# A change to a kernel

A Trainium2 kernel in raw Bass. Each change is traced through the code before it is run; then its result is given, and at the end why.

## The inputs

From the reference program:

~~~python
D_MODEL = 1024
BATCH = 1
SEQ = 1024
DEPTH = 1
DEC_BATCH = 1
DEC_SEQ = 32
PAST_LEN = 2048
CHUNK = 64
HEAD_DIM = 64
N_HEADS_DN = 8
N_HEADS_SB = 8
DN_WIDTH = N_HEADS_DN * HEAD_DIM
SB_WIDTH = N_HEADS_SB * HEAD_DIM
MIX_WIDTH = DN_WIDTH + SB_WIDTH
CONV_K = 4
CONV_DIM = 3 * DN_WIDTH
D_FF = 4 * D_MODEL
PLE_DIM = 256
SB_QBLOCK = 128
SB_SCALE = HEAD_DIM ** -0.5
NORM_EPS = 1e-6
SB_OFFSET = CONV_DIM + DN_WIDTH + 2 * N_HEADS_DN
IN_SPLITS = (CONV_DIM, CONV_DIM + DN_WIDTH, CONV_DIM + DN_WIDTH + N_HEADS_DN, SB_OFFSET,
             SB_OFFSET + SB_WIDTH, SB_OFFSET + 2 * SB_WIDTH)
IN_DIM = SB_OFFSET + 3 * SB_WIDTH
kernel_name = "hybrid_deltanet_stickbreak_stream_step"
_drawn_inputs = setup_inputs
def setup_inputs(seed: int = 0) -> dict:
    key = jax.random.key(seed)
    ks = jax.random.split(key, 32)
    f32 = jnp.float32
    def nrm(k, shape, scale):
        return jax.random.normal(k, shape, f32) * scale
    def gain(k, shape):
        return 1.0 + 0.05 * jax.random.normal(k, shape, f32)
    dt = jnp.exp(jax.random.uniform(ks[20], (DEPTH, N_HEADS_DN), f32, math.log(1e-3), math.log(1e-1)))
    return {
        "x_prompt": nrm(ks[0], (BATCH, SEQ, D_MODEL), 1.0),
        "x_sample": nrm(ks[1], (DEC_BATCH, DEC_SEQ, D_MODEL), 1.0),
        "cache_conv": nrm(ks[2], (DEPTH, DEC_BATCH, CONV_K - 1, CONV_DIM), 1.0),
        "state_delta": nrm(ks[3], (DEPTH, DEC_BATCH, N_HEADS_DN, HEAD_DIM, HEAD_DIM), 0.3),
        "cache_k": nrm(ks[4], (DEPTH, DEC_BATCH, PAST_LEN, N_HEADS_SB, HEAD_DIM), 1.0),
        "cache_v": nrm(ks[5], (DEPTH, DEC_BATCH, PAST_LEN, N_HEADS_SB, HEAD_DIM), 1.0),
        "p_prompt": nrm(ks[6], (DEPTH, BATCH, SEQ, PLE_DIM), 1.0),
        "p_sample": nrm(ks[7], (DEPTH, DEC_BATCH, DEC_SEQ, PLE_DIM), 1.0),
        "g_mix": gain(ks[8], (DEPTH, D_MODEL)),
        "w_in": nrm(ks[9], (DEPTH, D_MODEL, IN_DIM), D_MODEL ** -0.5),
        "conv_w": nrm(ks[10], (DEPTH, CONV_K, CONV_DIM), CONV_K ** -0.5),
        "a_log": jnp.log(jax.random.uniform(ks[11], (DEPTH, N_HEADS_DN), f32, 1.0, 16.0)),
        "dt_bias": dt + jnp.log(-jnp.expm1(-dt)),
        "g_out_dn": gain(ks[12], (DEPTH, HEAD_DIM)),
        "g_q_sb": gain(ks[13], (DEPTH, HEAD_DIM)),
        "g_k_sb": gain(ks[14], (DEPTH, HEAD_DIM)),
        "w_out": nrm(ks[15], (DEPTH, MIX_WIDTH, D_MODEL), MIX_WIDTH ** -0.5),
        "g_mlp": gain(ks[16], (DEPTH, D_MODEL)),
        "w_up": nrm(ks[17], (DEPTH, D_MODEL, D_FF), D_MODEL ** -0.5),
        "w_down": nrm(ks[18], (DEPTH, D_FF, D_MODEL), D_FF ** -0.5),
        "g_ple": gain(ks[19], (DEPTH, D_MODEL)),
        "w_ple_gate": nrm(ks[21], (DEPTH, D_MODEL, D_MODEL), D_MODEL ** -0.5),
        "w_ple_proj": nrm(ks[22], (DEPTH, PLE_DIM, D_MODEL), PLE_DIM ** -0.5),
    }
def setup_inputs(seed=0):
    import zlib
    import numpy as np
    out = dict(_drawn_inputs(seed))
    spreads = {}
    factors = {'g_out_dn': 3.507, 'g_q_sb': 5.949, 'g_ple': 29.689}
    for name, (base, spread) in spreads.items():
        noise = np.random.default_rng([zlib.crc32(name.encode()), seed]).standard_normal(out[name].shape)
        drawn = base * np.exp(spread * noise) if base else spread * noise
        out[name] = jnp.asarray(drawn.astype(out[name].dtype))
    for name, factor in factors.items():
        out[name] = (out[name] * factor).astype(out[name].dtype)
    return out
~~~

## The kernel

This version passes the check below. Parts that the changes do not touch are left out, as marked.

~~~python
from contextlib import ExitStack
import concourse.bass as bass
from concourse import mybir
F32 = mybir.dt.float32
F32R = mybir.dt.float32r
ALU = mybir.AluOpType
ACT = mybir.ActivationFunctionType
AX = mybir.AxisListType
P = 128
EPS = 1e-6
class Chain:
    def __init__(self, eng, sem):
        self.eng, self.sem, self.count, self.offset = eng, sem, 0, 0
# ... lines 14 to 17 left out
    def wait(self):
        self.eng.wait_ge(self.sem, self.count + self.offset)
    def link(self, instruction):
        self.mark(instruction)
        self.wait()
    def enter(self, i, per):
        self.start, self.per, self.offset = self.count, per, i * per
    def leave(self, trips):
        assert self.count - self.start == self.per, (self.count - self.start, self.per)
        self.count = self.start + self.per * trips
        self.offset = 0
def trunk_step(nc, x_prompt, x_sample, cache_conv, state_delta, cache_k, cache_v, p_prompt, p_sample, g_mix,
# ... lines 30 to 33 left out
    TP, TS = x_prompt.shape[1], x_sample.shape[1]
    T = TP + TS
    H, HD = a_log.shape[1], g_out_dn.shape[1]
    W = H * HD
# ... lines 38 to 41 left out
    KT = D // P
    NT = TP // P
    CH = T // 3
    WT = W // P
# ... lines 46 to 48 left out
    tile_rows = [P] * NT + [TS]
    NTT = len(tile_rows)
# ... lines 51 to 68 left out
    with ExitStack() as ctx:
        def sb(name, shape, dt=F32):
            return ctx.enter_context(nc.sbuf_tensor(name, shape, dt))
        def sem(name):
            return ctx.enter_context(nc.semaphore(name))
        act_hi = sb("act_hi", [P, KT, T], F32R)
        act_lo = sb("act_lo", [P, KT, T], F32R)
# ... lines 76 to 78 left out
        ident = sb("ident", [P, P])
        ones = sb("ones", [P, P])
        halves = sb("halves", [P, P])
        tri = sb("tri", [P, P])
        tri8 = sb("tri8", [P, P])
        neg_strict = sb("neg_strict", [P, P])
# ... lines 85 to 91 stand in the diff
        gates = sb("gates", [P, NTT, 2 * H])
        glog = sb("glog", [P, NTT, H])
        beta = sb("beta", [P, NTT, H])
        small = sb("small", [P, 64])
        heads_g = sb("heads_g", [P, 3, HD])
        dn_par = sb("dn_par", [P, 2, H])
        AW = 11776
        area = sb("area", [P, AW])
# ... lines 100 to 103 left out
        psum = ctx.enter_context(nc.psum_tensor("psum", [P, 8, 512], F32))
        def bank(b):
            return psum[:, b, :]
# ... lines 107 to 114 left out
        ab_split = sem("ab_split")
# ... lines 116 to 135 left out
        v_stored = sem("v_stored")
        z_silu = sem("z_silu")
# ... lines 138 to 143 stand in the diff
        dense_free = sem("dense_free")
        added = sem("added")
# ... lines 146 to 154 left out
        q_staged = sem("q_staged")
# ... lines 156 to 160 left out
        o_ready = sem("o_ready")
# ... lines 162 to 177 left out
        so_split = sem("so_split")
        c_loaded = sem("c_loaded")
        z_loaded = sem("z_loaded")
        gu_made = sem("gu_made")
        gc_ready = sem("gc_ready")
        eg_made = sem("eg_made")
# ... lines 184 to 189 stand in the diff
        sd2_made = sem("sd2_made")
        cn_made = sem("cn_made")
# ... lines 192 to 200 left out
        at_made = sem("at_made")
        qt_made = sem("qt_made")
        qg_made = sem("qg_made")
        m_ready = sem("m_ready")
        m_made = sem("m_made")
        t_ready = sem("t_ready")
        x_ready = sem("x_ready")
        t_made = sem("t_made")
        x_made = sem("x_made")
# ... lines 210 to 244 left out
        def carve(base, at, *shape):
            n = 1
            for d in shape:
                n *= d
            flat = base[:, at:at + n]
            if len(shape) == 1:
                return flat
            names = "abcd"[:len(shape)]
            return flat.rearrange(f"p ({' '.join(names)}) -> p {' '.join(names)}",
                                  **dict(zip(names, shape)))
# ... lines 255 to 262 left out
        tok0 = NTT * W
# ... lines 264 to 266 left out
        qk_buf = carve(area, tok0 + W, 2, HC)
        z_buf = carve(area, tok0 + 3 * W, 2, HC)
        XB = T + 6
        YB = T + 3
# ... lines 271 to 276 stand in the diff
        sp_e = carve(area, tok0 + 2 * NTT * H, NTT, H)
        tails_out = carve(area, tok0 + 4 * NTT * H, P)[0:72, :]
        ab_raw = sb("ab_raw", [P, KT, 2 * H])
        ab_hi = sb("ab_hi", [P, KT, 2 * H], F32R)
        ab_lo = sb("ab_lo", [P, KT, 2 * H], F32R)
# ... lines 282 to 300 left out
        d_gu = carve(area, 2560, H, P)
# ... lines 302 to 304 left out
        d_m = carve(area, 6144, H, P)
        d_t = carve(area, 7168, H, P)
        d_x = carve(area2, 2048, 2, H, P)
        d_at = carve(area, 8192, 2, H, P)
# ... lines 309 to 322 left out
        def place_of(h):
            return 4 * (h % 2) + h // 2
# ... lines 325 to 328 left out
        def value_banks(n):
            return psum[0:n, 6:8, 0:4 * HD].rearrange("p u (k d) -> p u k d", k=WT)
        def head_banks(b, rows, n):
            return psum[0:rows, b:b + 2, :].rearrange("p a (h t) -> p (a h) t", h=4)[:, :, 0:n]
# ... lines 333 to 339 stand in the diff
            return 2 * (LEVELS - 2) * c + 2 * (l - 1) + g + 1
        h_t = carve(area, 0, KT, T)
        wide = carve(area, KT * T, 3, T)
        xr_in = carve(area2, 0, 3, D)
        sg_buf = carve(area, KT * T, 2, 512)
        y_buf = carve(area, KT * T + 1024, 2, 512)
# ... lines 346 to 359 left out
        UNITS = 2 * NT
# ... lines 361 to 364 left out
        def _(sp):
# ... lines 366 to 375 left out
            for t, rows in enumerate(tile_rows):
# ... lines 377 to 379 left out
                if t == 2:
                    sp.dma_start(ab_raw[:], win[:, :, CD + W:SBCOL]).then_inc(ab_loaded, 16)
# ... lines 382 to 473 left out
        def _(pool):
# ... lines 475 to 485 left out
            own.wait()
            def keep(m, op, base, pattern, mult, fill=0.0):
                own.mark(pool.affine_select(out=m, in_=m, compare_op=op, fill=fill, base=base,
                                            pattern=pattern, channel_multiplier=mult))
            keep(ident[:], ALU.not_equal, 0, [[-1, P]], 1, 1.0)
            keep(tri[:], ALU.is_ge, 0, [[1, P]], -1)
            keep(tri8[:], ALU.is_ge, 0, [[1, P]], -1)
            keep(neg_strict[:], ALU.is_gt, 0, [[1, P]], -1)
            keep(below[:], ALU.is_gt, 0, [[-1, P]], 1)
# ... lines 495 to 501 stand in the diff
                keep(v, ALU.is_ge, -b, [[-2 * b, P // (2 * b)], [0, 2 * b]], 1)
                own.wait()
                keep(v, ALU.is_gt, 2 * b, [[2 * b, P // (2 * b)], [0, 2 * b]], -1)
                own.wait()
                keep(v, ALU.is_gt, b, [[0, P // (2 * b)], [-1, 2 * b]], 0)
            for j in range(4):
                own.wait()
                rows = below_s[TS * j:TS * (j + 1), 0, :]
                keep(rows, ALU.is_gt, 0, [[-1, TS]], 1)
            own.wait()
            own.mark(pool.tensor_scalar(below_s[:, 1, :], below_s[:, 0, :], -1.0, 1.0, ALU.mult, ALU.add))
            own.wait()
# ... lines 514 to 517 left out
            pool.tensor_tensor(ab_lo[:], ab_raw[:], ab_hi[:].bitcast(F32), ALU.subtract).then_inc(ab_split, 1)
            def split(turn, slot, used, count, hi=None, lo=None):
                hi = w_hi[:, slot, :] if hi is None else hi
                lo = w_lo[:, slot, :] if lo is None else lo
# ... lines 522 to 525 left out
                own.wait()
# ... lines 527 to 548 left out
            own.wait()
            pool.sem_inc(s_staged, 1)
            with pool.Fori(0, WT) as i:
                for j in range(UNITS):
                    u, t = j % 2, j // 2
                    pool.wait_ge(scores_ready, 1 + earlier(i, j, 2))
                    pool.wait_ge(q_staged, 1 + UNITS * i + j)
# ... lines 556 to 562 stand in the diff
                pool.wait_ge(dt_made, c + 1)
                own.link(tt(at, dt, b, ALU.mult))
                tt(at, at, neg_strict[0:n, 0:n].unsqueeze(1).to_broadcast([n, H, n]), ALU.mult).then_inc(dts_made, 1)
                pool.wait_ge(dts_made, c + 1)
                tt(qt, dt, tri8[0:n, 0:n].unsqueeze(1).to_broadcast([n, H, n]), ALU.mult).then_inc(dtq_made, 1)
                pool.wait_ge(dtq_made, c + 1)
                pool.wait_ge(cn_made, c + 1)
                eg = d_eg.rearrange("p (u k) t -> p u k t", u=2)
# ... lines 571 to 576 stand in the diff
                    s = NT % 2
                    pool.wait_ge(s_loaded, 16)
                el = d_el[:, s, :].rearrange("p (u k) -> p u k", u=2).unsqueeze(3)
# ... lines 580 to 595 stand in the diff
                own.enter(i, 4)
                for u in range(2):
                    split(i + 8, u, dense_ready, 4 * i + 2 * u + 10)
                own.leave(2)
# ... lines 600 to 610 left out
        def _(act):
# ... lines 612 to 615 left out
            act.activation(params[:], bank(7)[:, 0:100], ACT.Copy).then_inc(par_done, 1)
# ... lines 617 to 624 left out
            for t, rows in enumerate(tile_rows):
# ... lines 626 to 628 left out
                act.activation(act_hi[:, :, P * t:P * t + rows], token_banks(2 * (t % 2), rows),
                               ACT.Copy).then_inc(x_hi, 1)
            def place(y):
# ... lines 632 to 634 left out
                act.activation((q_t, k_t)[part][:, HT * h:HT * (h + 1), P * t:P * t + rows],
                               bank(2 + y % 2)[:, 0:HC].rearrange("p (k t) -> p k t", k=HT)[:, :, 0:rows],
                               ACT.Copy).then_inc(qk_placed, 1)
# ... lines 638 to 658 left out
            for y in range(2 * HALF, 3 * HALF):
                t, rows, c = y % NTT, tile_rows[y % NTT], HC * (y // NTT % 2)
                act.wait_ge(tok_ready, y + 1)
                act.activation(v_tok[0:rows, t, c:c + HC], bank(y % 2)[0:rows, 0:HC], ACT.Copy).then_inc(tok_free, 1)
# ... lines 663 to 665 left out
            for n in range(HALF):
# ... lines 667 to 671 left out
                act.wait_ge(z_made, n + 1)
                act.sem_inc(tok_free, 1)
# ... lines 674 to 679 stand in the diff
                for u in range(2):
                    own.mark(act.activation(into[:, 0:NT, a, u, :], both[:, 0:NT, a, :, u], ACT.Copy))
                    own.mark(act.activation(into[0:TS, NT, a, u, :], both[0:TS, NT, a, :, u], ACT.Copy))
            own.wait()
# ... lines 684 to 689 left out
            with act.Fori(0, 3) as i:
                own.enter(i, 8)
                for j in range(4):
                    m = 4 * i + j
                    act.wait_ge(dense_ready, m + 1)
                    own.wait()
# ... lines 696 to 703 left out
                    act.activation(x3[:, TP + 3:TP + 6].unsqueeze(2), hist[:, :, bass.ds(m, 1)], ACT.Copy).then_inc(xb_ready, 1)
# ... lines 705 to 712 left out
                    act.dma_start(dst[:, TP:T], cb[:, 0, TP + 3:T + 3]).then_inc(cs_stored, 16)
                own.leave(3)
            own.wait()
            act.sem_inc(tails_made, 1)
            act.wait_ge(tails_t, 1)
            act.activation(tails_out, bank(7)[0:72, 0:P], ACT.Copy).then_inc(tails_c, 1)
# ... lines 719 to 751 left out
            for g in range(2):
# ... lines 753 to 762 left out
                for n in range(5):
                    act.wait_ge(s_turned, 5 * g + n + 1)
                    rows, w = (P, 512) if n < 4 else (TS, P)
                    act.activation(at_buf[0:rows, n % 2, 0:w], bank(4 + n % 2)[0:rows, 0:w],
                                   ACT.Copy).then_inc(s_placed, 1)
                act.wait_ge(so_ready, g + 1)
                act.activation(o_buf[:, g, 0:HD], bank(7)[:, 0:HD], ACT.Copy).then_inc(so_copied, 1)
            act.wait_ge(so_split, 2)
            def prepare(c, s, n, first=False):
# ... lines 772 to 780 left out
                act.activation(d_el[:, s, :].unsqueeze(2), d_eg[:, :, n - 1:n], ACT.Copy).then_inc(el_made, 1)
# ... lines 782 to 789 left out
                act.activation(d_v[0:n, s, :], bank(7)[0:n, :], ACT.Copy).then_inc(kv_placed, 1)
            def output(c, n):
# ... lines 792 to 795 left out
                act.activation(small[0:n, 8:16], small[0:n, 0:8], ACT.Sqrt, scale=1.0 / HD,
                               bias=eps[0:n, :]).then_inc(osd_made, 1)
# ... lines 798 to 811 stand in the diff
            for t, rows in enumerate(tile_rows):
                act.wait_ge(xr_turned, t + 1)
                act.activation(h_t[:, :, P * t:P * t + rows], token_banks(2 * (t % 2), rows),
                               ACT.Copy).then_inc(h_placed, 1)
            def norm_squares(n, tiles):
# ... lines 817 to 824 left out
                for k in range(KT):
                    act.wait_ge(ntmp, KT * n + k + 1)
                    act.activation(act_hi[:, k, :], wide[:, k % 2, :], ACT.Copy).then_inc(nhi, 1)
# ... lines 828 to 839 left out
            for t, rows in enumerate(tile_rows):
                act.wait_ge(p_turned, t + 1)
                act.activation(hid_hi[:, 0:2, P * t:P * t + rows],
                               bank(6 + t % 2)[:, 0:256].rearrange("p (k t) -> p k t", k=2)[:, :, 0:rows],
                               ACT.Copy).then_inc(p_hi, 1)
# ... lines 845 to 851 left out
        def _(dve):
# ... lines 853 to 909 left out
            with dve.Fori(0, 3) as i:
                own.enter(i, 12)
                for j in range(4):
# ... lines 913 to 917 left out
                    for tap in range(4):
# ... lines 919 to 924 left out
                        else:
                            dve.scalar_tensor_tensor(out=yb, in0=x3[:, tap:tap + YB], scalar=w, in1=yb,
                                                     op0=ALU.mult, op1=ALU.add).then_inc(y_ready, 1)
# ... lines 928 to 937 left out
            with dve.Fori(0, WT) as i:
                own.enter(i, 3 * UNITS + 2 * NT)
                for j in range(UNITS):
                    u, w = j % 2, P * (j // 2 + 1)
                    keep, sig = keep_buf[:, u, :], sig_buf[:, u, :]
                    dve.wait_ge(sig_made, 1 + UNITS * i + j + 1)
# ... lines 944 to 947 left out
                    dve.tensor_tensor(sig[:, 0:w - 1], sig[:, 0:w - 1], keep[:, 1:w], ALU.mult).then_inc(att_made, 1)
# ... lines 949 to 953 left out
            for g in range(2):
# ... lines 955 to 959 left out
                dve.tensor_tensor(sig_s[:, 0:SW - 1], sig_s[:, 0:SW - 1], keep_s[:, 1:SW],
                                  ALU.mult).then_inc(s_att, 1)
                dve.wait_ge(so_turned, g + 1)
                src = psum[:, 5:7, 64:64 + TS]
                dst = act_hi[:, WT + 2 * g:WT + 2 * g + 2, TP:T]
                own.link(dve.tensor_copy(dst, src))
                dve.tensor_tensor(act_lo[:, WT + 2 * g:WT + 2 * g + 2, TP:T], src, dst.bitcast(F32),
# ... lines 967 to 976 stand in the diff
                   ALU.subtract).then_inc(t0_made, 1)
            def unit_norms(c, n):
# ... lines 979 to 981 left out
                tt(d_cn[:, :, 0:n], d_c[:, 0:KT, 0:n], rs, ALU.mult).then_inc(cn_made, 1)
            def decayed_queries(c, s, n):
                dve.wait_ge(cn_made, c + 1)
                for u in range(2):
                    rows = slice(HD * u, HD * (u + 1))
                    dve.scalar_tensor_tensor(out=d_qg[rows, s, :, 0:n], in0=d_cn[rows, 0:WT, 0:n], scalar=HD ** -0.5,
                                             in1=d_eg[rows, 4 * u:4 * u + 4, 0:n], op0=ALU.mult,
                                             op1=ALU.mult).then_inc(qg_made, 1)
            def decayed_keys(c, s, n):
# ... lines 991 to 993 left out
                tt(heads(d_kd[:, s], n), heads(bank(6), n), per_head(last, n, HD), ALU.mult).then_inc(kd_made, 1)
            def key_matrix(c, s, n):
                dve.wait_ge(g_ready, c + 1)
                dve.wait_ge(dts_made, c + 1)
                at = d_at[0:n, s, :, 0:n]
                tt(at, head_banks(4, n, n), at, ALU.mult).then_inc(at_made, 1)
            def query_matrix(c, s, n):
                dve.wait_ge(qk_ready, c + 1)
                dve.wait_ge(dtq_made, c + 1)
                qt = d_qt[0:n, s, :, 0:n]
                tt(qt, head_banks(6, n, n), qt, ALU.mult).then_inc(qt_made, 1)
            def rest_of_values(c, s, n):
                dve.wait_ge(ks_ready, c + 1)
                dve.wait_ge(kv_placed, c + 1)
                tt(heads(d_r, n), heads(d_v[:, s], n), value_banks(n), ALU.subtract).then_inc(r_made, 1)
            def new_values(c, n):
                dve.wait_ge(vn_ready, c + 1)
                b = per_head(beta[0:n, bass.ds(c, 1), :].rearrange("p o h -> p (o h)"), n, HD)
                tt(heads(d_vn, n), heads(bank(5), n), b, ALU.mult).then_inc(vn_made, 1)
            def new_state(c):
                dve.wait_ge(ds_ready, c + 1)
                dve.wait_ge(sdec_made, c + 1)
                tt(d_s, bank(5)[:, 0:4 * HD].rearrange("p (k e) -> p k e", k=WT), d_sd, ALU.add).then_inc(s_new, 1)
            def output_squares(c, n):
                dve.wait_ge(osq_made, c + 1)
                dve.tensor_reduce(small[0:n, 0:8], d_oq[0:n, :].rearrange("p (h d) -> p h d", h=H), AX.X,
                                  ALU.add).then_inc(ored_made, 1)
            def normed_output(c, n):
# ... lines 1022 to 1025 left out
                tt(d_on[0:n, :], d_on[0:n, :], d_z[0:n, :], ALU.mult).then_inc(on_made, 1)
            def split_output(c, n):
# ... lines 1028 to 1030 left out
                tt(act_lo[:, 0:WT, cols], src, act_hi[:, 0:WT, cols].bitcast(F32), ALU.subtract).then_inc(mix_split, 1)
            def mask(c, l, n):
                for g in range(2):
                    dve.wait_ge(m_ready, step_of(c, l, g))
# ... lines 1035 to 1056 stand in the diff
                        new_values(c - 1, P)
                    if scanned and l == 2:
                        output_squares(c - 1, P)
                    if prepared and l == 4:
# ... lines 1061 to 1071 stand in the diff
                        normed_output(c - 1, P)
                    if scanned and l == 3:
                        split_output(c - 1, P)
                    if prepared and l == 3:
                        decay_differences(c + 1, prepared)
                    if prepared and l == 4:
# ... lines 1078 to 1084 stand in the diff
            decayed_keys(0, 0, P)
            key_matrix(0, 0, P)
            query_matrix(0, 0, P)
# ... lines 1088 to 1101 left out
            def add_tile(J, b, k):
                dve.wait_ge(dense_ready, J + 1)
                h3 = h_t[:, k, :].rearrange("p o (c t) -> p (o c) t", c=3)
                dve.tensor_tensor(h3, psum[:, b:b + 3, 0:CH], h3, ALU.add).then_inc(added, 1)
# ... lines 1106 to 1109 left out
            def norm_scale(n, gain):
                dve.wait_ge(nsd, n + 1)
                own.link(dve.reciprocal(wide[:, 2, :], wide[:, 2, :]))
                def scaled(k):
                    dve.scalar_tensor_tensor(out=wide[:, k % 2, :], in0=h_t[:, k, :],
                                             scalar=params[:, gain + k:gain + k + 1], in1=wide[:, 2, :],
                                             op0=ALU.mult, op1=ALU.mult).then_inc(ntmp, 1)
# ... lines 1117 to 1152 left out
        def _(pe):
# ... lines 1154 to 1160 left out
            pe.transpose(bank(7)[:, 0:100], param_rows[0:100, :], ident[0:100, 0:100]).then_inc(par_t, 1)
# ... lines 1162 to 1170 left out
            def token_product(out, rows, t, w_h, w_l, K=KT, hi=act_hi, lo=act_lo):
                cols = slice(P * t, P * t + rows)
                for k in range(K):
                    pe.matmul(out, hi[:, k, cols], w_h(k), start=(k == 0), stop=False)
                    pe.matmul(out, hi[:, k, cols], w_l(k), start=False, stop=False)
                    last = pe.matmul(out, lo[:, k, cols], w_h(k), start=False, stop=(k == K - 1))
                return last
# ... lines 1178 to 1186 left out
            for b in range(8):
                pe.wait_ge(w_split, b + 1)
                for t, rows in enumerate(tile_rows):
                    y = NTT * b + t
                    pe.wait_ge(tok_free, y + 1)
                    token_product(bank(y % 2)[0:rows, 0:HC], rows, t, lambda k: whi_cols[:, b % 2, k, :],
# ... lines 1193 to 1213 stand in the diff
                for j in range(4):
                    slot, mm = j // 2, j % 2
# ... lines 1216 to 1222 left out
            pe.transpose(bank(7)[0:72, 0:P], tails[:].rearrange("p a i m -> p (a i m)"), ident[:]).then_inc(tails_t, 1)
            def scores(i, j):
                u, w = j % 2, P * (j // 2 + 1)
                pe.wait_ge(q_staged, 1 + UNITS * i + j + 1)
# ... lines 1227 to 1233 left out
            def turn_out(i, t):
                pe.wait_ge(o_copied, NT * i + t + 1)
                pe.transpose(bank(6 + t % 2)[:, P:2 * P], o_buf[:, t % 2, :], ident[:]).then_inc(o_turned, 1)
            def turn_weights(i, j):
                pe.wait_ge(att_made, UNITS * i + j + 1)
                pe.wait_ge(att_placed, 1 + UNITS * i + j)
# ... lines 1240 to 1243 left out
            def values(i, j):
                u, t = j % 2, j // 2
                pe.wait_ge(att_placed, 1 + UNITS * i + j + 1)
# ... lines 1247 to 1319 left out
            def group(b, h, n):
                return bank(b + h % 2)[0:n, P * (h // 2):P * (h // 2) + n]
# ... lines 1322 to 1344 left out
            def turn_keys(c, n):
                pe.wait_ge(cn_made, c + 1)
# ... lines 1347 to 1363 left out
            def values_of_state(c, s, n):
# ... lines 1365 to 1367 left out
                    last = pe.matmul(value(h, n), d_kg[half(h), s, h // 2, 0:n], d_s[half(h), h // 2, :],
                                     start=True, stop=True)
                last.then_inc(ks_ready, 1)
            def solved_values(c, s, n):
                pe.wait_ge(r_made, c + 1)
                for h in range(H):
                    cols = slice(HD * h, HD * (h + 1))
                    last = pe.matmul(bank(5)[0:n, cols], d_x[0:n, s, place_of(h), 0:n], d_r[0:n, cols],
                                     start=True, stop=True)
# ... lines 1377 to 1392 left out
            def turn_outputs(c, n):
                pe.wait_ge(on_made, c + 1)
# ... lines 1395 to 1433 stand in the diff
                    if scanned and l == 1:
                        solved_values(c - 1, 1 - s, P)
                    if prepared and l == 3:
# ... lines 1437 to 1443 stand in the diff
                        turn_outputs(c - 1, P)
                    if prepared and l == 3:
                        square_sums(c + 1, prepared)
                    if prepared and l == 4:
# ... lines 1448 to 1456 left out
            with pe.Fori(0, (NT - 2) // 2) as i:
                for u in range(2):
                    inverse(2 * i + u + 1, 1 - u, P, True, P)
            inverse(NT - 1, (NT - 1) % 2, P, True, TS)
            inverse(NT, NT % 2, TS, True, None)
            pe.wait_ge(s_loaded, 16)
            pe.wait_ge(x_made, step_of(NT, levels_of(TS) - 1, 1))
            values_of_state(NT, NT % 2, TS)
            solved_values(NT, NT % 2, TS)
            outputs(NT, NT % 2, TS)
            turn_outputs(NT, TS)
            pe.wait_ge(mix_split, 1 + CHUNKS)
            for t, rows in enumerate(tile_rows):
# ... lines 1470 to 1497 left out
            with pe.Fori(0, ROUNDS) as g:
                for j in range(PER):
# ... lines 1500 to 1503 left out
                    if j < 4:
# ... lines 1505 to 1507 left out
                        last = dense(3 * (j % 2), lambda k: whi_cols[:, slot, k, P * mm:P * mm + P],
                                     lambda k: wlo_cols[:, slot, k, P * mm:P * mm + P],
                                     before=(lambda k: pe.wait_ge(nlo, k + 1)) if j == 0 else None)
                    else:
# ... lines 1512 to 1514 left out
                        last = dense(3 * (j % 2), lambda k: whi_down[:, slot, k, P * mm:P * mm + P],
                                     lambda k: wlo_down[:, slot, k, P * mm:P * mm + P], 4, hid_hi, hid_lo,
                                     before=(lambda k: pe.wait_ge(hid_split, 1 + 4 * g + k + 1)) if j == 4 else None)
# ... lines 1518 to 1571 left out
~~~

## The check

Each version is built for the chip and then run in the instruction-level simulator with its race detector on. The run must end, and the outputs must be finite and agree with the reference within bounds. A version can fail by a data race, a semaphore race, a deadlock, NaN or inf, wrong values, a read of memory that it has not written, or a refusal by the build. The simulator fills memory that was never written with NaN and refuses most reads of bytes that still belong to an earlier tile.

## Change 1, to the kernel above

~~~diff
--- before.py
+++ after.py
@@ -85,7 +85,7 @@
         below = sb("below", [P, P])
         not_below = sb("not_below", [P, P])
         LEVELS = 7
-        level = sb("level", [P, LEVELS, P])
+        level = sb("level", [P, LEVELS - 1, P])
         eps = sb("eps", [P, 1])
         below_s = sb("below_s", [P, 2, TS])
         params = sb("params", [P, 100])
@@ -138,6 +138,8 @@
         z_made = sem("z_made")
         z_stored = [sem("z_stored0"), sem("z_stored1")]
         ab_ready = sem("ab_ready")
+        ab_copied = sem("ab_copied")
+        ab_turned = sem("ab_turned")
         ga = sem("ga")
         gd = sem("gd")
         dense_ready = sem("dense_ready")
@@ -184,6 +186,8 @@
         t0_made = sem("t0_made")
         t1_made = sem("t1_made")
         el_made = sem("el_made")
+        x0_made = sem("x0_made")
+        t0_ready = sem("t0_ready")
         dt_made = sem("dt_made")
         sq2_made = sem("sq2_made")
         ss_ready = sem("ss_ready")
@@ -271,6 +275,8 @@
         xb = carve(area, tok0 + 5 * W, 2, XB)
         yb = carve(area, tok0 + 5 * W + 2 * XB, YB)
         cb = carve(area, tok0 + 5 * W + 2 * XB + YB, 1, YB)
+        ab_flat = carve(area, tok0 + 5 * W + 2 * XB, T)[0:2 * H, :]
+        ab_t = ab_flat.rearrange("p (c t) -> p c t", c=3)
         tails = sb("tails", [P, 2, 3, NC])
         sp_x = carve(area, tok0, 2, NTT, H)
         sp_x = (sp_x[:, 0, :, :], sp_x[:, 1, :, :])
@@ -333,7 +339,7 @@
         def levels_of(n):
             return n.bit_length() - 1
         def step_of(c, l, g):
-            return 2 * LEVELS * c + 2 * l + g + 1
+            return 2 * (LEVELS - 1) * c + 2 * (l - 1) + g + 1
         def t_step(c, l, g):
             return 2 * (LEVELS - 1) * c + 2 * l + g + 1
         def t_product(c, l, g):
@@ -495,7 +501,12 @@
             keep(not_below[:], ALU.is_ge, 0, [[1, P]], -1)
             keep(halves[:, 0:HD], ALU.is_gt, HD, [[0, HD]], -1)
             keep(halves[:, HD:P], ALU.is_ge, -HD, [[0, HD]], 1)
-            for l in range(LEVELS):
+            v = level[:, 0, :].rearrange("p (n c) -> p n c", c=2)
+            own.wait()
+            keep(v, ALU.is_equal, -1, [[2, P // 2], [1, 2]], -1)
+            own.wait()
+            keep(v, ALU.is_gt, 0, [[0, P // 2], [1, 2]], 0)
+            for l in range(1, LEVELS - 1):
                 b = 1 << l
                 v = level[:, l, :].rearrange("p (n c) -> p n c", c=2 * b)
                 own.wait()
@@ -556,7 +567,14 @@
                     rows = slice(HD * u, HD * (u + 1))
                     src = q_t[rows, bass.ds(i, 1), P * t:P * (t + 1)].rearrange("p o t -> p (o t)")
                     pool.tensor_tensor(q_stage[rows, u, :], src, ones[rows, :], ALU.mult).then_inc(q_staged, 1)
+            pool.wait_ge(q_staged, 1 + UNITS * WT)
             tt = pool.tensor_tensor
+            def decay_logs(c, n, first=False):
+                if not first:
+                    pool.wait_ge(cn_made, c)
+                g = glog[0:n, bass.ds(c, 1), :].rearrange("p o h -> p h o").to_broadcast([n, H, n])
+                tt(d_gu[0:n, :, 0:n], tri[0:n, 0:n].unsqueeze(1).to_broadcast([n, H, n]), g,
+                   ALU.mult).then_inc(gu_made, 1)
             def decays(c, s, n):
                 b = beta[0:n, bass.ds(c, 1), :].rearrange("p o h -> p h o").to_broadcast([n, H, n])
                 dt, at, qt = (x[0:n, :, 0:n] for x in (d_dt, d_at[:, s], d_qt[:, s]))
@@ -571,6 +589,12 @@
                 own.link(tt(d_kg[0:HD, s, :, 0:n], d_cn[0:HD, WT:KT, 0:n], eg[0:HD, 0, :, 0:n], ALU.mult))
                 tt(d_kg[HD:P, s, :, 0:n], d_cn[HD:P, WT:KT, 0:n], eg[HD:P, 1, :, 0:n], ALU.mult).then_inc(kg_made, 1)
                 pool.wait_ge(kg_made, c + 1)
+            def first_level(c, s, n):
+                pool.wait_ge(at_made, c + 1)
+                at, x = d_at[0:n, s, :, 0:n], d_x[0:n, s, :, 0:n]
+                own.link(tt(x, at, level[0:n, 0, 0:n].unsqueeze(1).to_broadcast([n, H, n]), ALU.mult))
+                tt(x, x, ident[0:n, 0:n].unsqueeze(1).to_broadcast([n, H, n]), ALU.add).then_inc(x0_made, 1)
+                pool.wait_ge(x0_made, c + 1)
             def decay_state(c, s):
                 pool.wait_ge(s_new, c + 1)
                 if s is None:
@@ -580,16 +604,27 @@
                 own.link(tt(d_sd[0:HD], d_s[0:HD], el[0:HD, 0].to_broadcast([HD, WT, HD]), ALU.mult))
                 tt(d_sd[HD:P], d_s[HD:P], el[HD:P, 1].to_broadcast([HD, WT, HD]), ALU.mult).then_inc(sdec_made, 1)
                 pool.wait_ge(sdec_made, c + 1)
+            decay_logs(0, P, True)
             decays(0, 0, P)
+            decay_logs(1, P)
+            first_level(0, 0, P)
             decays(1, 1, P)
-            with pool.Fori(0, (NT - 2) // 2) as i:
-                own.enter(i, 6)
+            decay_logs(2, P)
+            first_level(1, 1, P)
+            with pool.Fori(0, (NT - 4) // 2) as i:
+                own.enter(i, 8)
                 for u in range(2):
                     decay_state(2 * i + u, u)
                     decays(2 * i + u + 2, u, P)
-                own.leave((NT - 2) // 2)
-            decay_state(NT - 2, (NT - 2) % 2)
-            decays(NT, NT % 2, TS)
+                    decay_logs(2 * i + u + 3, P)
+                    first_level(2 * i + u + 2, u, P)
+                own.leave((NT - 4) // 2)
+            for c in (NT - 4, NT - 3, NT - 2):
+                decay_state(c, c % 2)
+                decays(c + 2, c % 2, P if c + 2 < NT else TS)
+                if c + 3 <= NT:
+                    decay_logs(c + 3, P if c + 3 < NT else TS)
+                first_level(c + 2, c % 2, P if c + 2 < NT else TS)
             decay_state(NT - 1, (NT - 1) % 2)
             decay_state(NT, None)
             with pool.Fori(0, 2) as i:
@@ -674,6 +709,8 @@
                 act.dma_start(z_dram[P * t:P * t + rows, c:c + HC], z_buf[0:rows, n % 2, :])\
                    .then_inc(z_stored[n % 2], 16)
             act.wait_ge(ab_ready, 1)
+            act.activation(ab_t, psum[0:2 * H, 5:8, 0:CH], ACT.Copy).then_inc(ab_copied, 1)
+            act.wait_ge(ab_turned, 1)
             both = bank(6)[:, 0:2 * H * NTT].rearrange("p (t a k u) -> p t a k u", a=2, u=2, k=WT)
             into = gates[:].rearrange("p t (a u k) -> p t a u k", a=2, u=2)
             for a in range(2):
@@ -798,14 +835,38 @@
                 act.wait_ge(ot_ready, c + 1)
                 src = bank(5).rearrange("p (k t) -> p k t", k=WT)[:, :, 0:n]
                 act.activation(act_hi[:, 0:WT, bass.ds(P * c, n)], src, ACT.Copy).then_inc(mix_hi, 1)
+            def first_level(c, n):
+                for g in range(2):
+                    act.wait_ge(t0_ready, 2 * c + g + 1)
+                    act.activation(d_t[0:n, 4 * g:4 * g + 4, 0:n],
+                                   bank(g)[0:n, :].rearrange("p (h t) -> p h t", h=4)[:, :, 0:n],
+                                   ACT.Copy).then_inc(t_made, 1)
+            def last_level(c, s):
+                for g in range(2):
+                    act.wait_ge(m_ready, step_of(c, LEVELS - 1, g))
+                    act.activation(d_m[HD:P, 4 * g:4 * g + 4, 0:HD],
+                                   bank(g)[HD:P, :].rearrange("p (h t) -> p h t", h=4)[:, :, 0:HD],
+                                   ACT.Copy).then_inc(m_made, 1)
+                for g in range(2):
+                    act.wait_ge(x_ready, step_of(c, LEVELS - 1, g))
+                    act.activation(d_x[0:HD, s, 4 * g:4 * g + 4, HD:P],
+                                   bank(2 + g)[0:HD, :].rearrange("p (h t) -> p h t", h=4)[:, :, HD:P],
+                                   ACT.Copy).then_inc(x_made, 1)
             prepare(0, 0, P, True)
+            first_level(0, P)
             prepare(1, 1, P)
+            last_level(0, 0)
             with act.Fori(0, (NT - 2) // 2) as i:
                 for u in range(2):
+                    first_level(2 * i + u + 1, P)
                     output(2 * i + u, P)
                     prepare(2 * i + u + 2, u, P)
+                    last_level(2 * i + u + 1, 1 - u)
+            first_level(NT - 1, P)
             output(NT - 2, P)
             prepare(NT, NT % 2, TS)
+            last_level(NT - 1, (NT - 1) % 2)
+            first_level(NT, TS)
             output(NT - 1, P)
             output(NT, TS)
             act.wait_ge(s_stored, 32)
@@ -967,10 +1028,6 @@
                                   ALU.subtract).then_inc(so_split, 1)
             dve.memset(d_s, 0.0).then_inc(s_new, 1)
             tt = dve.tensor_tensor
-            def decay_logs(c, n):
-                square = [n, H, n]
-                g = glog[0:n, bass.ds(c, 1), :].rearrange("p o h -> p h o").to_broadcast(square)
-                tt(d_gu[0:n, :, 0:n], tri[0:n, 0:n].unsqueeze(1).to_broadcast(square), g, ALU.mult).then_inc(gu_made, 1)
             def decay_differences(c, n):
                 dve.wait_ge(eg_made, c + 1)
                 tt(d_dt[0:n, :, 0:n], head_banks(6, n, n), d_gc[0:n, :].unsqueeze(2).to_broadcast([n, H, n]),
@@ -1035,22 +1092,19 @@
                     tt(d_m[0:n, 4 * g:4 * g + 4, 0:n], bank(g)[0:n, :].rearrange("p (h t) -> p h t", h=4)[:, :, 0:n],
                        level[0:n, l, 0:n].unsqueeze(1).to_broadcast([n, 4, n]), ALU.mult).then_inc(m_made, 1)
             def renew(c, s, l, n):
-                eye = ident[0:n, 0:n].unsqueeze(1).to_broadcast([n, 4, n])
                 for g in range(2):
                     hs = slice(4 * g, 4 * g + 4)
-                    m, t_, x_ = d_m[0:n, hs, 0:n], d_t[0:n, hs, 0:n], d_x[0:n, s, hs, 0:n]
+                    t_, x_ = d_t[0:n, hs, 0:n], d_x[0:n, s, hs, 0:n]
                     pt, px = (bank(b + g)[0:n, :].rearrange("p (h t) -> p h t", h=4)[:, :, 0:n] for b in (0, 2))
-                    if l == 0:
-                        dve.wait_ge(m_made, step_of(c, l, g))
-                        tt(t_, m, eye, ALU.add).then_inc(t_made, 1)
-                    elif l < levels_of(n) - 1:
+                    if l < levels_of(n) - 1:
                         dve.wait_ge(t_ready, t_product(c, l, g))
                         tt(t_, pt, t_, ALU.add).then_inc(t_made, 1)
                     dve.wait_ge(x_ready, step_of(c, l, g))
-                    tt(x_, px, eye if l == 0 else x_, ALU.add).then_inc(x_made, 1)
+                    tt(x_, px, x_, ALU.add).then_inc(x_made, 1)
             def inverse(c, s, n, scanned, prepared):
                 for l in range(levels_of(n)):
-                    mask(c, l, n)
+                    if 0 < l < LEVELS - 1:
+                        mask(c, l, n)
                     if scanned and l == 0:
                         rest_of_values(c - 1, 1 - s, P)
                     if scanned and l == 1:
@@ -1061,11 +1115,8 @@
                         unit_norms(c + 1, prepared)
                     if prepared and l == 5:
                         decayed_keys(c + 1, 1 - s, prepared)
-                    if prepared and l == 6:
-                        query_matrix(c + 1, 1 - s, prepared)
-                    renew(c, s, l, n)
-                    if prepared and l == 0:
-                        decay_logs(c + 1, prepared)
+                    if 0 < l < LEVELS - 1:
+                        renew(c, s, l, n)
                     if scanned and l == 1:
                         new_state(c - 1)
                     if scanned and l == 2:
@@ -1078,7 +1129,8 @@
                         decayed_queries(c + 1, 1 - s, prepared)
                     if prepared and l == 5:
                         key_matrix(c + 1, 1 - s, prepared)
-            decay_logs(0, P)
+                    if prepared and l == 6:
+                        query_matrix(c + 1, 1 - s, prepared)
             decay_differences(0, P)
             unit_norms(0, P)
             decayed_queries(0, 0, P)
@@ -1193,21 +1245,23 @@
                                   lambda k: wlo_cols[:, b % 2, k, :]).then_inc(tok_ready, 1)
                     if 1 <= y <= 2 * HALF:
                         turn_qk(y - 1)
-            pe.wait_ge(ab_split, 1)
-            for t, rows in enumerate(tile_rows):
-                last = token_product(bank(6)[0:rows, 2 * H * t:2 * H * (t + 1)], rows, t,
-                                     lambda k: ab_hi[:, k, :], lambda k: ab_lo[:, k, :])
-            last.then_inc(ab_ready, 1)
-            def dense(base, lhs_hi, lhs_lo, K=KT, hi=act_hi, lo=act_lo, before=None):
+            def dense(base, lhs_hi, lhs_lo, K=KT, hi=act_hi, lo=act_lo, before=None, rows=P):
                 for k in range(K):
                     if before:
                         before(k)
                     for w, a in ((lhs_hi, hi), (lhs_hi, lo), (lhs_lo, hi)):
                         for c in range(3):
-                            last = pe.matmul(bank(base + c)[:, 0:CH], w(k), a[:, k, CH * c:CH * (c + 1)],
+                            last = pe.matmul(bank(base + c)[0:rows, 0:CH], w(k), a[:, k, CH * c:CH * (c + 1)],
                                              start=(k == 0 and w is lhs_hi and a is hi),
                                              stop=(k == K - 1 and w is lhs_lo))
                 return last
+            pe.wait_ge(ab_split, 1)
+            dense(5, lambda k: ab_hi[:, k, :], lambda k: ab_lo[:, k, :], rows=2 * H).then_inc(ab_ready, 1)
+            pe.wait_ge(ab_copied, 1)
+            for t, rows in enumerate(tile_rows):
+                last = pe.transpose(bank(6)[0:rows, 2 * H * t:2 * H * (t + 1)],
+                                    ab_flat[:, P * t:P * t + rows], ident[0:2 * H, 0:2 * H])
+            last.then_inc(ab_turned, 1)
             pe.wait_ge(tok_free, 4 * HALF + 2)
             pe.wait_ge(qk_placed, 2 * HALF)
             with pe.Fori(0, 3) as i:
@@ -1395,39 +1449,58 @@
                 for k in range(WT):
                     last = pe.transpose(bank(5)[:, P * k:P * k + n], d_on[0:n, P * k:P * (k + 1)], ident[0:n, 0:n])
                 last.then_inc(ot_ready, 1)
+            def first_level(c, s, n):
+                pe.wait_ge(x0_made, c + 1)
+                for g in range(2):
+                    for h in range(g, H, 2):
+                        last = pe.transpose(group(0, h, n), d_x[0:n, s, place_of(h), 0:n], ident[0:n, 0:n])
+                    last.then_inc(t0_ready, 1)
             def level_products(c, s, l, n):
                 for g in range(2):
-                    if l == 0:
-                        pe.wait_ge(at_made, c + 1)
-                    else:
-                        pe.wait_ge(t_made, t_step(c, l - 1, g))
+                    pe.wait_ge(t_made, t_step(c, l - 1, g))
                     for h in range(g, H, 2):
-                        if l == 0:
-                            last = pe.transpose(group(0, h, n), d_at[0:n, s, place_of(h), 0:n], ident[0:n, 0:n])
-                        else:
-                            last = pe.matmul(group(0, h, n), d_at[0:n, s, place_of(h), 0:n],
-                                             d_t[0:n, place_of(h), 0:n], start=True, stop=True)
+                        last = pe.matmul(group(0, h, n), d_at[0:n, s, place_of(h), 0:n],
+                                         d_t[0:n, place_of(h), 0:n], start=True, stop=True)
                     last.then_inc(m_ready, 1)
             def renewing_products(c, s, l, n):
                 for g in range(2):
                     pe.wait_ge(m_made, step_of(c, l, g))
-                    if l > 0:
+                    if l > 1:
                         pe.wait_ge(x_made, step_of(c, l - 1, g))
-                        if l < levels_of(n) - 1:
-                            for h in range(g, H, 2):
-                                last = pe.matmul(group(0, h, n), d_x[0:n, s, place_of(h), 0:n],
-                                                 d_m[0:n, place_of(h), 0:n], start=True, stop=True)
-                            last.then_inc(t_ready, 1)
+                    if l < levels_of(n) - 1:
+                        for h in range(g, H, 2):
+                            last = pe.matmul(group(0, h, n), d_x[0:n, s, place_of(h), 0:n],
+                                             d_m[0:n, place_of(h), 0:n], start=True, stop=True)
+                        last.then_inc(t_ready, 1)
                     for h in range(g, H, 2):
-                        m = d_m[0:n, place_of(h), 0:n]
-                        if l == 0:
-                            last = pe.transpose(group(2, h, n), m, ident[0:n, 0:n])
-                        else:
-                            last = pe.matmul(group(2, h, n), m, d_x[0:n, s, place_of(h), 0:n], start=True, stop=True)
+                        last = pe.matmul(group(2, h, n), d_m[0:n, place_of(h), 0:n], d_x[0:n, s, place_of(h), 0:n],
+                                         start=True, stop=True)
+                    last.then_inc(x_ready, 1)
+            def last_level_products(c, s):
+                for g in range(2):
+                    pe.wait_ge(t_made, t_step(c, LEVELS - 2, g))
+                    for h in range(g, H, 2):
+                        last = pe.matmul(bank(g)[:, P * (h // 2):P * (h // 2) + HD],
+                                         d_at[0:HD, s, place_of(h), :], d_t[0:HD, place_of(h), 0:HD],
+                                         start=True, stop=True)
+                    last.then_inc(m_ready, 1)
+            def last_renewing_products(c, s):
+                for g in range(2):
+                    pe.wait_ge(m_made, step_of(c, LEVELS - 1, g))
+                    pe.wait_ge(x_made, step_of(c, LEVELS - 2, g))
+                    for h in range(g, H, 2):
+                        last = pe.matmul(bank(2 + g)[:, P * (h // 2) + HD:P * (h // 2 + 1)],
+                                         d_m[HD:P, place_of(h), :], d_x[HD:P, s, place_of(h), HD:P],
+                                         start=True, stop=True)
                     last.then_inc(x_ready, 1)
             def inverse(c, s, n, scanned, prepared):
                 for l in range(levels_of(n)):
-                    level_products(c, s, l, n)
+                    if l == 0:
+                        first_level(c, s, n)
+                    elif l < LEVELS - 1:
+                        level_products(c, s, l, n)
+                    else:
+                        last_level_products(c, s)
                     if scanned and l == 0:
                         pe.wait_ge(qt_made, c + 1)
                         values_of_state(c - 1, 1 - s, P)
@@ -1437,7 +1510,10 @@
                         decay_sums(c + 1, prepared)
                     if prepared and l == 5:
                         key_products(c + 1, prepared)
-                    renewing_products(c, s, l, n)
+                    if 0 < l < LEVELS - 1:
+                        renewing_products(c, s, l, n)
+                    elif l:
+                        last_renewing_products(c, s)
                     if scanned and l == 1:
                         outputs(c - 1, 1 - s, P)
                     if scanned and l == 2:
~~~

### Trace

**1. Hunks in order.**
- `level` shrinks from 7 planes to 6.
- New semaphores: `ab_copied`, `ab_turned`, `x0_made`, `t0_ready`.
- `ab_flat`/`ab_t` are carved from `area` at `tok0 + 5*W + 2*XB`, 16 partitions.
- `step_of` becomes 12 per chunk.
- The Pool builds `level[:, 0]` by a new pattern.
- Pool gains `decay_logs` (writes `d_gu`) and `first_level` (writes `d_x`), with a new order.
- ACT copies `psum[0:16, 5:8]` to `ab_t`, and gains `first_level` (`d_t`, `t_made`) and `last_level` (`d_m`, `d_x`, `m_made`, `x_made`).
- DVE loses `decay_logs`, the level 0 and level 6 masks and renewals; `query_matrix` moves.
- PE computes the gates through `dense(5, ...)` plus transposes, and gets separate first and last levels.

**2. Constants.** NT = 8, TS = 32, T = 1056, CH = 352, H = 8, LEVELS = 7. `levels_of(128)` = 7 and `levels_of(32)` = 5. `mask` reads `level` only for l = 1..5, so six planes suffice.

**3. Is plane 0 right?** `is_equal` with base -1, multiplier -1 keeps column = row + 1; the second `keep` retains odd columns. That gives (even row, odd column) pairs. The old level 0 selected (odd, even) in the transposed matrix and then transposed it. The two agree, and adding `ident` gives the same first X.

**4. Gates.** `dense` writes banks 5, 6, 7, rows 0:16, 352 fp32 columns each, under 512. ACT copies after `ab_ready`, PE transposes after `ab_copied`, ACT reads bank 6 after `ab_turned`. `ab_flat` needs 1056 of the 1059-wide `yb`. DVE's later `yb` writes follow `dense_ready`, which PE raises after the transposes. Closed.

**5. Pool counts and order.** Per half trip the links were 3 (`own.enter(i, 6)`); `first_level` adds one, so 8. Trips: (8-4)//2 = 2, c = 0..3, then 4, 5, 6. Logs reach chunk 8 and stop. `first_level(2)` waits `at_made >= 3`, given by `key_matrix(2)` at level 5 of chunk 1; no later Pool step is needed for it. `decay_state(1)` waits `s_new >= 2`, given in chunk 1 level 1. No cycle.

**6. `d_gu` hand-over.** `decay_logs(c)` waits `cn_made >= c`. The norm of chunk c-1 follows `decay_differences`, which waits `eg_made`, downstream of PE's reading. For c = 0 there is only `pool.wait_ge(q_staged, 1 + UNITS * WT)`, while DVE formerly wrote it after `so_split`. Could PE still read what lies at `area` 2560..3584? The carves of `q_t` and `v_tok` are left out, so this stays open.

**7. `d_x` slot reuse.** Pool `first_level(c+1)` waits `at_made >= c+2`, raised by DVE at level 5 of chunk c, after `new_values(c-1)` waited `vn_ready`, which is after PE's `solved_values(c-1)`. Closed.

**8. `solved_values` lacks a wait on `x_made`.** It waits only `r_made`, which formerly implied DVE's last x. Now ACT writes the last block. PE's `level_products(c+1, 1)` waits `t_made` from ACT's `first_level(c+1)`, which follows `last_level(c)` in ACT's queue; the Trainium skill's PSUM page calls ScalarE's queue strict FIFO. PE reaches `solved_values(c)` after that wait. Closed.

**9. Two producers of `t_made`.** Per chunk, 0 to 7: ACT 2, DVE 10. DVE renews only after both `m_ready` of level 1, which PE gives after both ACT increments. ACT's next pair follows `t0_ready`, after PE waited t level 5, g = 1. Ordered.

**10. Two producers of `m_made`.** DVE's last is 12c+10 (level 5, g = 1), issued before any level 5 renewal. ACT's first needs `m_ready` 12c+11, which PE gives after `t_made` of level 5. DVE's next mask needs PE past `m_made` 12c+12. Ordered.

**11. Two producers of `x_made`.** Chunk 0 values: DVE gives 1..10, ACT should give 11 and 12. DVE's order in `renew(0, 0, 5, 128)` is t(g0), x(g0) → 9, t(g1), x(g1) → 10. PE at level 6 waits `t_made` for g0 and g1 only, then enters `last_renewing_products`.

For g = 0 PE waits `m_made >= 11` and `x_made >= 9`, multiplies into bank 2, raises `x_ready` to 11. ACT waits `x_ready >= 11`, copies, and does `.then_inc(x_made, 1)`. For g = 1 PE waits `m_made >= 12` and `x_made >= 10`.

Is DVE's x(g1) ordered before ACT's first increment? ACT has waited `m_ready` 12, which rests on `t_made` of (5, g1). In DVE's queue x(g1) comes after that t, so it is not covered. PE's `x_made >= 9` covers only x(g0).

**12. Does anything else order them?** ACT's `prepare(1, 1, P)` precedes `last_level(0, 0)`, with some waits left out. What DVE prepares for chunk 1 before that point (`decayed_keys` at level 5) comes before `renew` of level 5; `key_matrix(1)` comes after it, but its `at_made` is awaited by Pool. PE has no printed wait between `last_level_products` and `last_renewing_products`: the guarded calls there are for l = 0, 1, 3 and 5. So the printed lines give no order.

**13. Consequence.** The value 10 on `x_made` can come from DVE's x(g1) or from ACT's copy for g0. Should ACT's come first, PE reads `d_x` of group 1 and writes bank 3 while DVE still adds from bank 3 into `d_x`. On usual timing DVE finishes first, so the numbers would be right, yet the wait can be met by a different increment. The pattern recurs in chunks 0 to 7. Between ACT's 12 and DVE's 13 the order holds by the chain of step 8.

**14. Last-level arithmetic.** `d_m[HD:P, ..., 0:HD]` is new and columns 64:128 are stale, but those reach only output rows 64:128, which are not copied. ACT copies rows 0:64, columns 64:128, a block still zero in X, so copy equals add. K = 64 operands both start at partition 64. Legal.

**15. Tail.** For chunk 8, `step_of(8, 4, 1)` = 104 = 96 + 8. Reached, no deadlock.

**16. Weighing.** Counts, masks and arithmetic close. The open question on the first `d_gu` write rests on omitted carves. The firm finding is `x_made` with unordered increments from DVE and ACT at level 6, g = 1, present on every schedule; the data conflict behind it is only possible by timing. The forecast is a semaphore race.

Verdict before the run: it fails with a semaphore race (chance of passing: 22 in 100).

### Result

The version failed with a data race.

~~~text
RaceCondition: Single-core race (core 0)
READ(area) without proper synchronization with prior op WRITE(area) which is Pool instruction #149, but this READ is only synchronized with Pool instructions through #146.
Prior Instruction I-727 :  PL TensorTensor wait:S[q_staged]>=65 out=[dt.float32@area_set+2560:[[11776, 128], [1, 1024]]] in=[dt.float32@tri_set:[[128, 128], [0, 8], [1, 128]], dt.float32@glog_set:[[72, 128], [1, 8], [0, 128]]] op=AluOpType.mult  update:S[gu_made]++1
Current Instruction I-7287 :  PE Matmult out=[dt.float32@psum_set+3648:[[4096, 128], [1, 64]]] in=[dt.float32@area_set:R[PE_tmp_7285][[11776, 128], [1, 64]], dt.float32@area_set+10432:[[11776, 128], [1, 128]]] start_tensor_calc=False stop_tensor_calc=True tile_size=(128, 128) tile_position=(0, 0)  update:S[o_ready]++1
~~~

## Trying a fix

Step 6 left this open. Pool #149, I-727, is `decay_logs(0, P, True)`: 1024 columns at `area` 2560, behind `q_staged` >= 65 (1 + 16 * 4). PE's I-7287, raising `o_ready`, still reads `area`. Pool needs `so_split` 2. Step 11's early `x_made` is mended too, by waiting for g = 1.

~~~diff
--- before.py
+++ after.py
@@ -569,4 +569,5 @@
                     pool.tensor_tensor(q_stage[rows, u, :], src, ones[rows, :], ALU.mult).then_inc(q_staged, 1)
             pool.wait_ge(q_staged, 1 + UNITS * WT)
+            pool.wait_ge(so_split, 2)
             tt = pool.tensor_tensor
             def decay_logs(c, n, first=False):
@@ -1488,5 +1489,5 @@
                 for g in range(2):
                     pe.wait_ge(m_made, step_of(c, LEVELS - 1, g))
-                    pe.wait_ge(x_made, step_of(c, LEVELS - 2, g))
+                    pe.wait_ge(x_made, step_of(c, LEVELS - 2, 1))
                     for h in range(g, H, 2):
                         last = pe.matmul(bank(2 + g)[:, P * (h // 2) + HD:P * (h // 2 + 1)],
~~~

`so_split` 2 follows DVE's wait for `so_turned` 2, so Pool inherits the order that protected the old DVE write. Attention needs nothing from Pool after the staging, so no cycle appears. Waiting for both level 5 `x_made` increments puts ACT's two behind them, and DVE needs only `x_ready` already given. No count changes. The risk is a hidden fault in left-out waits of `prepare` or the PE's preparation; passing is likelier than not. Chance of passing: 77 in 100.

The patched version passed the check.

The run confirms that the patched version passes the simulator's check; it was not run on a chip. Waiting for `so_split` 2 cures the `area` race and gives up only starting the first logs during the attention, which the old DVE write did not do either. PE's lines that raise `so_turned` are left out, so that its order covers all of PE's attention reads of `area` rests on the passing run. The `x_made` line orders ACT's increments behind both of DVE's, and gives up the overlap of PE's group 0 product with DVE's group 1 sum. No run tested that hunk alone.

## Why change 1 failed

The deciding rule is in the Trainium skill's architecture page: engines run in parallel, and unsynchronised access to the same memory is a real hazard. Pool raises `q_staged` itself, so waiting for it orders none of PE's later reads. Before the change, DVE made the write after its `so_turned` waits and the `so_split` increments. A chip could read logs for values (not run).

The trace in hindsight. Step 6 reached the place and stopped: "The carves of `q_t` and `v_tok` are left out, so this stays open." It noted that DVE formerly wrote after `so_split`, but did not ask who raises `q_staged`. The printed `.then_inc(q_staged, 1)` on `pool.tensor_tensor(q_stage[rows, u, :], ...)` answers that. `tok0 = NTT * W` is 4608, which made it likely that token data fill the first columns of `area`. Step 16 then ranked this open question below `x_made` and forecast a semaphore race, while the run reported a data race.

The `x_made` fault of steps 11 to 13 is inferred from the printed waits alone, since some waits of `prepare` on ACT are left out: by the printed ones, ACT's increment is ordered neither after PE's wait for 10 nor after DVE's increment for g = 1, which that wait counts. The first run stopped at another fault, and the patched version mends both, so no run shows this one.

To carry over. When a write into a reused scratch region moves to another engine, list the waits its old place inherited and ask, for each semaphore of the new wait, which engine raises it; one raised by the moving engine itself says nothing of the readers still to come.
